# A change to a kernel

A Trainium2 kernel in raw Bass. Each change is traced through the code before it is run; then its result is given, and at the end why.

## The inputs

From the reference program:

~~~python
D_MODEL = 1024
BATCH = 1
SEQ = 256
DEPTH = 1
GRID_W = 64
Q_BLOCK = 128
ROPE_THETA = 10000.0
EPS = 1e-6
H_A = 8
QK_NOPE = 64
QK_ROPE = 32
V_DIM_A = 64
Q_LORA = 256
KV_LORA = 128
H_B = 8
KV_B = 2
HD_B = 64
D_FF = 4 * D_MODEL
PLE_DIM = 256
IN_SPLITS = [Q_LORA, KV_LORA + QK_ROPE, H_B * HD_B, KV_B * HD_B, KV_B * HD_B, D_MODEL, D_MODEL]
D_IN = sum(IN_SPLITS)
DEPTH_2 = 2
BLOCK_Q = 128
D_FF_2 = 2816
GLA_HEADS = 4
GLA_DK = 64
GLA_DV = 128
GLA_GATE_RANK = 16
GLA_GATE_NORMALIZER = 16.0
GLA_CHUNK = 64
FOX_HEADS = 8
FOX_DH = 64
DSA_HEADS = 16
DSA_DH = 64
DSA_LATENT = 256
IDX_HEADS = 8
IDX_DIM = 64
TOPK_MAX = 256
T5_BUCKETS = 32
T5_MAX_DIST = 128
N_EVEN = (DEPTH_2 + 1) // 2
N_ODD = DEPTH_2 // 2
EVEN_SIZES = (GLA_HEADS * GLA_DK, GLA_HEADS * GLA_DK, GLA_HEADS * GLA_DV, GLA_HEADS * GLA_DV, GLA_GATE_RANK,
              FOX_HEADS * FOX_DH, FOX_HEADS * FOX_DH, FOX_HEADS * FOX_DH, FOX_HEADS)
D_IN_EVEN = sum(EVEN_SIZES)
D_IN_ODD = sum(ODD_SIZES)
def setup_inputs(seed=0):
    out = dict(first_inputs(seed))
    for name, value in second_inputs(seed + 1).items():
        if name != "x":
            out[name + "_2"] = value
    return out
def setup_inputs(seed=0):
    import zlib
    import numpy as np
    out = dict(_drawn_inputs(seed))
    spreads = {}
    factors = {'g_mix': 3.051,
     'g_qa': 4.685,
     'g_kva': 3.415,
     'g_qn': 5.531,
     'g_kn': 4.638,
     'g_ple': 3.424,
     'gla_b_gate_2': 4.844,
     'gla_norm_g_2': 3.801,
     'mla_kv_norm_g_2': 7.814,
     'final_norm_g_2': 2.722}
    for name, (base, spread) in spreads.items():
        noise = np.random.default_rng([zlib.crc32(name.encode()), seed]).standard_normal(out[name].shape)
        drawn = base * np.exp(spread * noise) if base else spread * noise
        out[name] = __import__('jax').numpy.asarray(drawn.astype(out[name].dtype))
    for name, factor in factors.items():
        out[name] = (out[name] * factor).astype(out[name].dtype)
    return out
~~~

## The kernel

This version passes the check below. Parts that the changes do not touch are left out, as marked.

~~~python
from contextlib import ExitStack
import concourse.bass as bass
from concourse import mybir
import numpy as np
F = mybir.dt.float32
R = mybir.dt.float32r
ACT = mybir.ActivationFunctionType
ALU = mybir.AluOpType
AX = mybir.AxisListType
S = 256
D = 1024
CW = 2048
NRAW = 3
NHL = 4
EPS = 1e-6
NEG = -1e30
GONE = -3e38
H2 = 2816
def plan():
    out = []
    def cols(tag, w, k, c0, n, kts=None):
        out.append((tag, [(w, 128 * t, c0, n) for t in (kts or range(k))]))
# ... lines 23 to 28 stand in the diff
    cols("wqb", "w_qb", 2, 0, 768)
    cols("wkvb", "w_kvb", 1, 0, 1024)
    for g in range(8):
        cols(f"gate{g}", "w_in", 8, 1184 + 256 * g, 256)
# ... lines 33 to 56 stand in the diff
    for g in range(2):
        cols(f"go{g}", "even_in", 8, 1024 + 256 * g, 256)
    cols("qg", "even_in", 8, 0, 256)
    cols("kg", "even_in", 8, 256, 256)
    for n, c0 in (("qf", 1552), ("kf", 2064)):
# ... lines 62 to 69 stand in the diff
    cols("kwi", "odd_in", 8, 1792, 72)
    for g in range(2):
        cols(f"qi{g}", "odd_in", 8, 1280 + 256 * g, 256)
    for g in range(4):
# ... lines 74 to 81 stand in the diff
             cosA=(896, 64), sinA=(960, 64), cosB=(1024, 128), sinB=(1152, 128), hot=(1280, 512), sel=(1792, 1024),
             mhalf=(2816, 16))
NCONST = 2832
GAIN = dict(g_mix=(0, 8), g_qa=(8, 2), g_kva=(10, 1), g_mlp=(11, 8), g_ple=(19, 8), n00=(27, 8), n01=(35, 8),
            n02=(43, 8), n10=(51, 8), n11=(59, 8), n12=(67, 8), g_gla=(75, 1), g_ckv=(76, 2))
NGAIN = 78
def constants():
# ... lines 89 to 96 left out
    put("ident", np.eye(128))
    put("tri", le)
    put("ones", np.ones((128, 128)))
# ... lines 100 to 111 left out
    def tok(a):
# ... lines 113 to 127 left out
class Lane:
    def __init__(self, sem):
        self.sem, self.n, self.q, self.seen = sem, 0, [], {}
    def add(self, fn, after, mark=True):
        waits = []
        todo = list(after)
        while todo:
# ... lines 135 to 137 left out
            elif w is not None and self.seen.get(w[0].name, 0) < w[1]:
                self.seen[w[0].name] = w[1]
                waits.append(w)
        self.q.append((waits, fn, self.sem if mark else None, 1))
        if mark:
            self.n += 1
            return (self.sem, self.n)
        return None
    def dma(self, out, in_, sem, value, after):
        self.add(lambda e: e.dma_start(out, in_), after, mark=False)
        waits, fn, _, _ = self.q.pop()
        self.q.append((waits, fn, sem, 16))
        return (sem, value)
    def play(self, eng):
        for waits, fn, sem, by in self.q:
# ... lines 153 to 155 left out
            if sem is not None:
                ins.then_inc(sem, by)
def program(nc, W, XIN, PT_IN, CST, GNS, GQK, GFIN, GFIN2, GLAG, FOXB, T5, OUT):
    P = plan()
    with ExitStack() as ctx:
        def sb(name, shape, dt=F):
            return ctx.enter_context(nc.sbuf_tensor(name, shape, dt))
        def sem(name):
            return ctx.enter_context(nc.semaphore(name))
        ps = [ctx.enter_context(nc.psum_tensor(f"ps{i}", [128, 512], F)) for i in range(8)]
        raw = sb("raw", [128, NRAW, CW])
        whi = sb("whi", [128, NHL, CW], R)
        wlo = sb("wlo", [128, NHL, CW], R)
        X = sb("X", [128, 2, D])
        xn = sb("xn", [128, 2, D])
        xnf = xn[:, :, :].rearrange("p t d -> p (t d)")
        hh = sb("hh", [128, 8, S], R)
        hl = sb("hl", [128, 8, S], R)
        cst = sb("cst", [128, NCONST])
        gns = sb("gns", [128, NGAIN])
        pbuf = sb("pbuf", [128, 3, 512])
        ptb = sb("ptb", [128, 2, 512])
# ... lines 178 to 183 stand in the diff
        scratch = nc.dram_tensor("t5_rows", [16, 512], F, kind="Internal")
        PE, AC, VE, PO, SP = [Lane(sem(n)) for n in ("s_pe", "s_act", "s_dve", "s_pool", "s_sp")]
        s_raw = [sem(f"s_raw{i}") for i in range(NRAW)]
        s_in = sem("s_in")
        s_x = sem("s_x")
        s_misc = sem("s_misc")
        s_t5w = sem("s_t5w")
        s_bias = [sem(f"s_bias{i}") for i in range(3)]
        s_gf = sem("s_gf")
        s_out = sem("s_out")
        def C(name, rows=128):
            o, n = CONST[name]
            return cst[0:rows, o:o + n]
        def G(name):
            o, n = GAIN[name]
            return gns[:, o:o + n]
        def far(o, n):
            return fa[:, o:o + n]
        def rar(o, n):
            return ra[:, o:o + n]
        def vcopy(o, i, *w):
            return VE.add(lambda e: e.tensor_copy(o, i), w)
        def vtt(o, a, b, op, *w):
            return VE.add(lambda e: e.tensor_tensor(o, a, b, op), w)
        def vts(o, a, s1, s2, op0, op1, *w):
            if s2 is None:
                return VE.add(lambda e: e.tensor_scalar(o, a, s1, None, op0), w)
            return VE.add(lambda e: e.tensor_scalar(o, a, s1, s2, op0, op1), w)
        def vstt(o, a, s, b, op0, op1, *w):
            return VE.add(lambda e: e.scalar_tensor_tensor(out=o, in0=a, scalar=s, in1=b, op0=op0, op1=op1), w)
# ... lines 214 to 219 left out
        def act(o, i, f, *w, scale=1.0, bias=None, accum=None):
            if bias is None and accum is None:
                return AC.add(lambda e: e.activation(o, i, f, scale=scale), w)
            if accum is None:
                return AC.add(lambda e: e.activation(o, i, f, bias=bias, scale=scale), w)
            if bias is None:
                return AC.add(lambda e: e.activation(o, i, f, scale=scale, accum_out=accum), w)
            return AC.add(lambda e: e.activation(o, i, f, bias=bias, scale=scale, accum_out=accum), w)
        def ppow(o, a, n, *w):
            ex = C("mhalf")[:, 0:1].to_broadcast([128, n])
            return PO.add(lambda e: e.tensor_tensor(o, a, ex, ALU.pow), w)
        def mm(o, l, r, first, last, *w, mark=False):
            return PE.add(lambda e: e.matmul(o, l, r, start=first, stop=last, skip_group_check=True), w, mark)
        def tp(o, i, *w, mark=False):
            n = i.shape[0]
            ident = C("ident")[0:n, 0:n]
            return PE.add(lambda e: e.transpose(o, i, ident), w, mark)
        free = {b: [] for b in range(8)}
        def all_now():
            return [(l.sem, l.n) for l in (PE, AC, VE, PO) if l.n]
        loaded, ready, used = {}, {}, {}
        width = [sum(n for *_, n in pieces) for _, pieces in P]
        def load(i):
            if i < len(P):
                k = i % NRAW
                loaded[i] = SP.dma(raw[:, k, 0:width[i]], W[i, :, 0:width[i]], s_raw[k], 16 * (i // NRAW + 1),
                                   [ready.get(i - NRAW)])
        def split(i):
            if i < len(P):
                r, h, l = (a[:, i % n, 0:width[i]] for a, n in ((raw, NRAW), (whi, NHL), (wlo, NHL)))
                t = act(h, r, ACT.Copy, loaded[i], used.get(i - NHL))
                ready[i] = vtt(l, r, h.bitcast(F), ALU.subtract, t)
                load(i + NRAW)
        at = [0]
        def take(tag):
            i = at[0]
# ... lines 256 to 264 stand in the diff
            return mm(o, ll, rh, False, last, mark=mark)
        def gemm_b(tag, xh, xl, nk, wd, outs, *w):
            i = take(tag)
            s = i % NHL
            w = (ready[i],) + w
            for f, o in enumerate(outs):
                for k in range(nk):
                    c = k * wd + f * 128
                    t = mm3(o, whi[:, s, c:c + 128], wlo[:, s, c:c + 128], xh[:, k, :], xl[:, k, :],
                            k == 0, k == nk - 1, *w, mark=(f == len(outs) - 1 and k == nk - 1))
                    w = ()
            done(i, t)
            return t
        def gemm_a(tag, xh, xl, ks, wd, outs, first, last, *w):
            i = take(tag)
            s = i % NHL
            w = (ready[i],) + w
            for n, k in enumerate(ks):
                for t in range(2):
                    tk = slice(128 * t, 128 * t + 128)
                    for c, o in enumerate(outs[t]):
                        a = n * wd + c * 512
                        b = min(a + 512, (n + 1) * wd)
                        tok = mm3(o, xh[:, k, tk], xl[:, k, tk], whi[:, s, a:b], wlo[:, s, a:b],
                                  first and n == 0, last and n == len(ks) - 1, *w,
                                  mark=(n == len(ks) - 1 and t == 1 and c == len(outs[t]) - 1))
                        w = ()
            done(i, tok)
            return tok
        def wide_a(tag, xh, xl, banks, *w):
            outs = [[ps[b][:, :]] for b in banks]
            gemm_a(tag + ".0", xh, xl, range(4), 512, outs, True, False, *w, [free[b] for b in banks])
            return gemm_a(tag + ".1", xh, xl, range(4, 8), 512, outs, False, True)
        def norm_stat(src, d, junk, o, *w):
            ss = [act(junk(t), src(t), ACT.Square, *w, accum=st[:, t:t + 1]) for t in range(2)]
            m = vts(st[:, 2:4], st[:, 0:2], 1.0 / d, EPS, ALU.mult, ALU.add, *ss)
            return ppow(o, st[:, 2:4], 2, m)
        def norm_t(src, d, gain, oh, ol, *w, banks=(0, 1, 2, 3)):
            nk = d // 128
            r = norm_stat(src, d, lambda t: xn[:, t, 0:d], st[:, 4:6], *w)
            y = [vts(xn[:, t, 0:d], src(t), st[:, 4 + t:5 + t], None, ALU.mult, None, r) for t in range(2)]
            toks = []
            for k0 in range(0, nk, 2):
                b = banks[(k0 // 2) % len(banks)]
                kk = range(k0, min(k0 + 2, nk))
                for k in kk:
                    for t in range(2):
                        c = (k - k0) * 256 + t * 128
                        tr = tp(ps[b][:, c:c + 128], xn[:, t, k * 128:(k + 1) * 128], y, free[b],
                                mark=(k == kk[-1] and t == 1))
                hs = [act(oh[:, k, :], ps[b][:, (k - k0) * 256:(k - k0 + 1) * 256], ACT.Copy, tr, *w,
                          scale=gain[:, k:k + 1]) for k in kk]
                for k in kk:
                    lo = vstt(ol[:, k, :], ps[b][:, (k - k0) * 256:(k - k0 + 1) * 256], gain[:, k:k + 1],
                              oh[:, k, :].bitcast(F), ALU.mult, ALU.subtract, hs, *w)
# ... lines 320 to 335 stand in the diff
            off = (0, 128) if causal else (0, 256)
            kl = (128, 256) if causal else (256, 256)
            tot = off[1] + kl[1]
            s1, s2, p3, pt, pv, ex, pair = {}, {}, {}, {}, {}, {}, {}
            outs = []
            def scores(h):
                hd = heads[h]
                b = h % 3
                for t in range(2):
                    o = ps[b][:, off[t]:off[t] + kl[t]]
                    more = hd.get("more")
                    s1[h] = mm(o, hd["q"](t), hd["k"](kl[t]), True, more is None, *w, free[b],
                               mark=(t == 1 and more is None))
                    if more is not None:
                        s1[h] = mm(o, more(t)[0], more(t)[1], False, True, mark=(t == 1))
            def soft(h):
                hd = heads[h]
                b = h % 3
                sl = h % 3
                if hd.get("ev") is not None:
                    src = stt[:, h % 2, 0:tot]
                    e = hd["ev"](ps[b], src, s1[h], ex.get(h - 2))
                    free[b] = [e]
                else:
                    src = ps[b][:, 0:tot]
                    e = s1[h]
                c = 16 + 6 * (h % 8)
                nm, sm, rs = st[:, c:c + 2], st[:, c + 2:c + 4], st[:, c + 4:c + 6]
# ... lines 364 to 411 left out
        SPX = AC.dma(X[:, :, :], XIN.rearrange("(t p) d -> p t d", p=128), s_x, 16, [])
# ... lines 413 to 417 left out
        IN = (s_in, k)
# ... lines 419 to 422 left out
        n1 = norm_t(lambda t: X[:, t, :], D, G("g_mix"), hh, hl, SPX, IN)
# ... lines 424 to 437 left out
        for c, bs in ((0, (4, 5)), (1, (6, 7))):
# ... lines 439 to 443 left out
        t0 = gemm_a("z2", hh, hl, range(8), 160, [[ps[0][:, 0:160]], [ps[1][:, 0:160]]], True, True, free[0], free[1])
# ... lines 445 to 449 left out
        nck = norm_t(lambda t: z[:, t, 256:384], 128, G("g_kva"), ckh, ckl, zt, (PE.sem, PE.n), banks=(3,))
        outs = [[ps[4][:, :], ps[5][:, 0:256]], [ps[6][:, :], ps[7][:, 0:256]]]
        t0 = gemm_a("wqb", cqh, cql, range(2), 768, outs, True, True, ncq, [free[b] for b in (4, 5, 6, 7)])
# ... lines 453 to 517 left out
        free[0] = [y]
# ... lines 519 to 529 left out
        sq = tmp[:, 0:1280].rearrange("p (t c) -> p t c", t=2)
        toks = []
# ... lines 532 to 575 left out
        free[3] = [y]
# ... lines 577 to 590 left out
        now = all_now()
# ... lines 592 to 599 left out
        mt = []
        ma = far(4096, 2048).rearrange("p (s c) -> p s c", s=4)
        last_g = (PE.sem, PE.n)
        for c in range(2):
            toks = []
            for n, nm in enumerate(("oa", "ob")):
                i = take(f"{nm}{c}")
                s = i % NHL
                for f in range(4):
                    b = (4, 5)[f // 2] if n == 0 else (6, 7)[f // 2]
                    for k in range(4):
                        a = k * 512 + f * 128
                        t0 = mm3(ps[b][:, 256 * (f % 2):256 * (f % 2) + 256], whi[:, s, a:a + 128], wlo[:, s, a:a + 128],
                                 oh[:, 4 * n + k, :], ol[:, 4 * n + k, :], k == 0, k == 3, ready[i], at1, free[b],
                                 mark=(k == 3 and f % 2 == 1))
                    if f % 2:
                        toks.append(t0)
                done(i, t0)
            for f2 in range(2):
                fs = 4 * c + 2 * f2
                m1, m2 = ma[:, 2 * f2, :], ma[:, 2 * f2 + 1, :]
                a = vtt(m1, ps[4 + f2][:, :], sg[:, fs:fs + 2, :].rearrange("p a b -> p (a b)"), ALU.mult, toks[f2], gt, now, mt)
                b = vtt(m2, ps[6 + f2][:, :], sg[:, 8 + fs:10 + fs, :].rearrange("p a b -> p (a b)"), ALU.mult, toks[2 + f2])
                free[4 + f2], free[6 + f2] = [a], [b]
                a = vtt(m1, m1, m2, ALU.add, a, b)
# ... lines 625 to 710 stand in the diff
        glT = fa[0:17, 48:304]
        gk = far(304, 512).rearrange("p (t c) -> p t c", t=2)
        ga, ge = far(816, 512), far(1328, 512)
        lf = far(1840, 16).rearrange("p (t c) -> p t c", t=2)
        la, lb = far(1856, 16), far(1872, 16)
        vg = far(1888, 1024).rearrange("p (t c) -> p t c", t=2)
        go = far(2912, 1024)
# ... lines 718 to 727 left out
        nFT = fa[0:8, 10592:10848]
        Ft = far(10848, 16).rearrange("p (t c) -> p t c", t=2)
        mh = rar(0, 2048).rearrange("p (k c) -> p k c", k=8)
        ml = rar(2048, 2048).rearrange("p (k c) -> p k c", k=8)
        t0 = gemm_a("small", hh, hl, range(8), 24, [[ps[0][:, 0:24]], [ps[1][:, 0:24]]], True, True, nm, free[0], free[1])
# ... lines 733 to 741 left out
        free[2] = [g1]
        for t in range(2):
            t0 = mm(ps[3][:, 256 * t:256 * t + 256], glT[:, 128 * t:128 * t + 128], gw[:, :], True, True, g1, IN, free[3],
                    mark=(t == 1))
# ... lines 746 to 752 left out
        free[3] = [lg]
# ... lines 754 to 756 left out
        t0 = wide_a("vg", hh, hl, (4, 5))
# ... lines 758 to 772 left out
        free[2] = [y]
# ... lines 774 to 779 left out
        t0 = gemm_b("qg", hh, hl, 8, 256, [ps[0][:, 0:256], ps[0][:, 256:512]], free[0])
        yq = vstt(qd.rearrange("p r c -> p (r c)"), ps[0][:, :], 0.125, eG.rearrange("p r c -> p (r c)"),
                  ALU.mult, ALU.mult, t0, e1)
        free[0] = [yq]
        t0 = gemm_b("kg", hh, hl, 8, 256, [ps[1][:, 0:256], ps[1][:, 256:512]], free[1])
        yk = vtt(kdc.rearrange("p r c -> p (r c)"), ps[1][:, :], enG.rearrange("p r c -> p (r c)"), ALU.mult, t0, e2)
        ye = vtt(ke.rearrange("p r c -> p (r c)"), ps[1][:, :], eE.rearrange("p r c -> p (r c)"), ALU.mult, e3)
        free[1] = [ye]
        mm(ps[3][0:8, 0:256], lf[:, 0, :], cst[:, CONST["tri"][0]:CONST["tri"][0] + 256], True, False, lff, free[3])
        t0 = mm(ps[3][0:8, 128:256], lf[:, 1, :], C("tri"), False, True, mark=True)
        yf = vts(nFT, ps[3][0:8, 0:256], -1.0, None, ALU.mult, None, t0)
        free[3] = [yf]
        mm(ps[3][:, 0:8], C("tri"), lf[:, 0, :], True, True, free[3])
        mm(ps[3][:, 8:16], C("ones"), lf[:, 0, :], True, False)
        t0 = mm(ps[3][:, 8:16], C("tri"), lf[:, 1, :], False, True, mark=True)
        yF = vcopy(Ft, ps[3][:, 0:16].rearrange("p (t c) -> p t c", t=2), t0)
        free[3] = [yF]
# ... lines 797 to 805 left out
        ya = []
# ... lines 807 to 816 left out
        free[6] = [y]
# ... lines 818 to 830 left out
        gm = []
        og, ov = xnf[:, 0:1024].rearrange("p (s c) -> p s c", s=2), xnf[:, 1024:2048].rearrange("p (s c) -> p s c", s=2)
# ... lines 833 to 859 left out
        now = all_now()
# ... lines 861 to 863 left out
        ft = [now]
        for n, (nme, dst, sc) in enumerate((("qf", qf, 0.125), ("kf", kf, 1.0))):
            for g in range(2):
                b = 2 * n + g
                t0 = gemm_b(f"{nme}{g}", hh, hl, 8, 256, [ps[b][:, 0:256], ps[b][:, 256:512]], free[b])
                y = act(dst[:, 2 * g:2 * g + 2, :], ps[b][:, :].rearrange("p (h c) -> p h c", h=2), ACT.Copy, t0, now,
                        scale=sc)
                free[b] = [y]
                ft.append(y)
        t0 = wide_a("vf", hh, hl, (4, 5))
        for t in range(2):
            y = act(vf[:, t, :], ps[4 + t][:, :], ACT.Copy, t0, now)
            free[4 + t] = [y]
            ft.append(y)
        cm = C("cm")
        def head_f(h):
            lo = 64 * (h % 2)
            def ev(bank, src, t, w):
                vstt(src[:, 0:128], bank[:, 0:128], Ft[:, 0, h:h + 1], cm[:, 128:256], ALU.add, ALU.add, t, w)
                return vstt(src[:, 128:384], bank[:, 128:384], Ft[:, 1, h:h + 1], cm, ALU.add, ALU.add)
            return dict(q=lambda t: qf[lo:lo + 64, h // 2, 128 * t:128 * t + 128],
                        k=lambda n: kf[lo:lo + 64, h // 2, 0:n],
# ... lines 886 to 896 stand in the diff
        kT = far(2048, 2048).rearrange("p (k c) -> p k c", k=8)
        vv = far(4096, 2048).rearrange("p (t c) -> p t c", t=2)
        ck = far(6144, 512).rearrange("p (t c) -> p t c", t=2)
        qiT = far(6656, 1024).rearrange("p (k c) -> p k c", k=4)
        kiT = far(7680, 256)
        ki = far(7936, 256).rearrange("p (t c) -> p t c", t=2)
        wi = far(8192, 16).rearrange("p (t c) -> p t c", t=2)
# ... lines 904 to 907 left out
        top = [st[:, 200 + 8 * t:208 + 8 * t] for t in range(2)]
        bring = far(9360, 768).rearrange("p (s c) -> p s c", s=3)
        bsum = far(10128, 1152).rearrange("p (s c) -> p s c", s=3)
        t0 = mm(ps[0][0:16, :], t5s[:, :], C("hot", 32), True, True, IN, free[0], mark=True)
        y = vcopy(fa[0:16, 10592:11104], ps[0][0:16, :], t0, now)
        free[0] = [y]
        t5w = PO.dma(scratch.ap(), fa[0:16, 10592:11104], s_t5w, 16, [y])
        t0 = gemm_a("ckv", hh, hl, range(8), 256, [[ps[1][:, 0:256]], [ps[2][:, 0:256]]], True, True, nm, free[1], free[2])
        cy = []
        for t in range(2):
            y = act(ck[:, t, :], ps[1 + t][:, 0:256], ACT.Copy, t0, now)
            free[1 + t] = [y]
            cy.append(y)
        t0 = gemm_a("kwi", hh, hl, range(8), 72, [[ps[3][:, 0:72]], [ps[0][:, 0:72]]], True, True, free[3], free[0])
# ... lines 922 to 929 left out
        for g in range(2):
            t0 = gemm_b(f"qi{g}", hh, hl, 8, 256, [ps[1 + g][:, 0:256], ps[1 + g][:, 256:512]], free[1 + g])
            y = act(qiT[:, 2 * g:2 * g + 2, :], ps[1 + g][:, :].rearrange("p (h c) -> p h c", h=2), ACT.Copy, t0, now,
                    scale=0.125)
# ... lines 934 to 938 left out
        free[3] = [y]
# ... lines 940 to 944 left out
        av, rt = None, {}
# ... lines 946 to 999 left out
        t0 = gemm_a("uv", ch, cl, range(2), 1024, accs, True, True, [free[b] for b in range(4)])
# ... lines 1001 to 1009 left out
        def bias_load(h):
            k = h % 3
            src = bass.AP(sapp.tensor, 512 * h + 128, [[1, 128], [1, 256]])
            tk = PO.dma(bring[:, k, :], src, s_bias[k], 16 * (h // 3 + 1), [t5w, ba.get(h - 3), mk, uvt])
            for t in range(2):
# ... lines 1015 to 1017 left out
                ba[h] = PO.add(lambda e, o=o, back=back, m_=m_: e.tensor_tensor(o, back, m_, ALU.add),
                               [tk, mk, bu.get(h - 3)])
        def head_d(h):
            lo = 64 * (h % 2)
            def ev(bank, src, t, w):
                bu[h] = vtt(src, bank[:, 0:384], bsum[:, h % 3, :], ALU.add, t, w, ba[h])
                if h + 3 < 16:
                    bias_load(h + 3)
                return bu[h]
            return dict(q=lambda t: qT[lo:lo + 64, h // 2, 128 * t:128 * t + 128],
                        k=lambda n: kT[lo:lo + 64, h // 2, 0:n],
                        v=lambda k: vv[:, k, 64 * h:64 * h + 64], ev=ev)
# ... lines 1030 to 1044 stand in the diff
        def _(e):
            SP.play(e)
            e.wait_ge(*out)
            e.wait_ge(*t5w)
        @block.tensor
        def _(e):
            PE.play(e)
        @block.scalar
# ... lines 1053 to 1058 left out
        def _(e):
            PO.play(e)
def layout(inputs):
    a = {k: np.asarray(v) for k, v in inputs.items()}
    w = {n: a[n][0] for n in ("w_in", "w_qb", "w_kvb", "w_oa", "w_ob", "w_o", "w_up", "w_down", "w_ple_gate", "w_ple")}
    for layer in range(2):
        for half in range(2):
            w[f"ffn_in{layer}{half}"] = a["ffn_w_in_2"][layer, half]
            w[f"ffn_out{layer}{half}"] = a["ffn_w_out_2"][layer, half]
# ... lines 1068 to 1075 left out
        for name, r0, c0, n in pieces:
# ... lines 1077 to 1098 left out
def kernel(**inputs):
# ... lines 1100 to 1103 left out
    args = [nc.dram_tensor(n, a.shape, mybir.dt.from_np(a.dtype), kind="ExternalInput").ap() for n, a in arrays.items()]
    args.append(nc.dram_tensor("out_dram", (S, D), F, kind="ExternalOutput").ap())
# ... lines 1106 to 1108 left out
~~~

## The check

Each version is built for the chip and then run in the instruction-level simulator with its race detector on. The run must end, and the outputs must be finite and agree with the reference within bounds. A version can fail by a data race, a semaphore race, a deadlock, NaN or inf, wrong values, a read of memory that it has not written, or a refusal by the build. The simulator fills memory that was never written with NaN and refuses most reads of bytes that still belong to an earlier tile.

## Change 1, to the kernel above

~~~diff
--- before.py
+++ after.py
@@ -23,6 +23,18 @@
     def wide(tag, w, c0):
         for part in range(2):
             cols(f"{tag}.{part}", w, 8, c0, 512, range(4 * part, 4 * part + 4))
+    def halves(*tags):
+        for part in range(2):
+            for tag, w, c0 in tags:
+                cols(f"{tag}.{part}", w, 8, c0, 512, range(4 * part, 4 * part + 4))
+    def grouped(n, ups, tag, w):
+        for g in range(n):
+            for u, src, c0 in ups:
+                cols(f"{u}{g}", src, 8, c0 + 256 * g, 256)
+            if 1 <= g < n - 2:
+                cols(f"{tag}{g - 1}", w, 0, 0, 1024, (2 * g - 2, 2 * g - 1))
+        for g in range(n - 3, n):
+            cols(f"{tag}{g}", w, 0, 0, 1024, (2 * g, 2 * g + 1))
     wide("z0", "w_in", 0)
     wide("z1", "w_in", 512)
     cols("z2", "w_in", 8, 1024, 160)
@@ -33,24 +45,16 @@
     for c in range(2):
         cols(f"oa{c}", "w_oa", 4, 512 * c, 512)
         cols(f"ob{c}", "w_ob", 4, 512 * c, 512)
-    wide("o0", "w_o", 0)
-    wide("o1", "w_o", 512)
-    for g in range(17):
-        if g < 16:
-            cols(f"up{g}", "w_up", 8, 256 * g, 256)
-        if g >= 1:
-            cols(f"dn{g - 1}", "w_down", 0, 0, 1024, (2 * g - 2, 2 * g - 1))
+    halves(("o0", "w_o", 0), ("o1", "w_o", 512))
+    grouped(16, [("up", "w_up", 0)], "dn", "w_down")
+    cols("pg0.0", "w_ple_gate", 0, 0, 512, range(4))
+    cols("pg1.0", "w_ple_gate", 0, 512, 512, range(4))
+    cols("pg0.1", "w_ple_gate", 0, 0, 512, range(4, 8))
     cols("ple", "w_ple", 2, 0, 1024)
-    wide("pg0", "w_ple_gate", 0)
-    wide("pg1", "w_ple_gate", 512)
+    cols("pg1.1", "w_ple_gate", 0, 512, 512, range(4, 8))
     def ffn(layer, half):
         a, b = f"ffn_in{layer}{half}", f"ffn_out{layer}{half}"
-        for g in range(12):
-            if g < 11:
-                cols(f"fa{layer}{half}.{g}", a, 8, 256 * g, 256)
-                cols(f"fb{layer}{half}.{g}", a, 8, H2 + 256 * g, 256)
-            if g >= 1:
-                cols(f"fd{layer}{half}.{g - 1}", b, 0, 0, 1024, (2 * g - 2, 2 * g - 1))
+        grouped(11, [(f"fa{layer}{half}.", a, 0), (f"fb{layer}{half}.", a, H2)], f"fd{layer}{half}.", b)
     ffn(0, 0)
     out.append(("small", [("even_in", 128 * t, c, n) for t in range(8) for c, n in ((1536, 16), (3088, 8))]))
     wide("vg", "even_in", 512)
@@ -62,8 +66,7 @@
         for g in range(2):
             cols(f"{n}{g}", "even_in", 8, c0 + 256 * g, 256)
     wide("vf", "even_in", 2576)
-    wide("eo0", "even_out", 0)
-    wide("eo1", "even_out", 512)
+    halves(("eo0", "even_out", 0), ("eo1", "even_out", 512))
     ffn(0, 1)
     ffn(1, 0)
     cols("ckv", "odd_in", 8, 1024, 256)
@@ -74,8 +77,7 @@
         cols(f"q{g}", "odd_in", 8, 256 * g, 256)
     cols("uk", "w_ukT", 2, 0, 1024)
     cols("uv", "w_uv", 2, 0, 1024)
-    wide("oo0", "odd_out", 0)
-    wide("oo1", "odd_out", 512)
+    halves(("oo0", "odd_out", 0), ("oo1", "odd_out", 512))
     ffn(1, 1)
     return out
 CONST = dict(ident=(0, 128), tri=(128, 128), ones=(256, 128), tri64=(384, 128), m64=(512, 128), cm=(640, 256),
@@ -178,6 +180,7 @@
         ra = sb("ra", [128, 4096], R)
         fa = sb("fa", [128, 11456])
         st = sb("st", [128, 256])
+        rbb = sb("rbb", [128, 2, 256])
         gw = sb("gw", [17, 256])
         fb8 = sb("fb8", [128, 8])
         t5s = sb("t5s", [32, 16])
@@ -256,9 +259,16 @@
             assert P[i][0] == tag, (P[i][0], tag)
             at[0] += 1
             return i
-        def done(i, tok):
+        held = []
+        def done(i, tok, hold=False):
             used[i] = tok
-            split(i + NHL)
+            if hold:
+                held.append(i + NHL)
+            else:
+                split(i + NHL)
+        def release():
+            while held:
+                split(held.pop(0))
         def mm3(o, lh, ll, rh, rl, first, last, *w, mark=False):
             mm(o, lh, rh, first, False, *w)
             mm(o, lh, rl, False, False)
@@ -320,16 +330,121 @@
                 free[b] = [lo]
                 toks.append(lo)
             return toks
-        def residual(banks, scale, tok):
+        ACC = [[0, 1], [2, 3]]
+        accs = [[ps[b][:, :] for b in r] for r in ACC]
+        joins = [0]
+        junk = {}
+        def add_half(c, scale, tok):
             out = []
             for t in range(2):
-                for c in range(2):
-                    b = banks[t][c]
-                    xs = X[:, t, c * 512:(c + 1) * 512]
-                    r = vstt(xs, ps[b][:, :], scale, xs, ALU.mult, ALU.add, tok)
-                    free[b] = [r]
-                    out.append(r)
+                b = ACC[t][c]
+                xs = X[:, t, c * 512:(c + 1) * 512]
+                r = vstt(xs, ps[b][:, :], scale, xs, ALU.mult, ALU.add, tok)
+                free[b] = [r]
+                out.append(r)
             return out
+        def square_half(q, c, rt):
+            out = []
+            for t in range(2):
+                sl = slice(c * 512, (c + 1) * 512)
+                junk[t, c] = act(xn[:, t, sl], X[:, t, sl], ACT.Square, rt[t], junk.get((t, c)),
+                                 accum=st[:, q + 2 * c + t:q + 2 * c + t + 1])
+                out.append(junk[t, c])
+            return out
+        def turn_half(c, gain, rt):
+            toks = []
+            for p in range(2):
+                b = ACC[p][c]
+                for k in range(4 * c + 2 * p, 4 * c + 2 * p + 2):
+                    for t in range(2):
+                        o = (k % 2) * 256 + t * 128
+                        tr = tp(ps[b][:, o:o + 128], X[:, t, k * 128:(k + 1) * 128], rt, free[b],
+                                mark=(k % 2 == 1 and t == 1))
+                for k in range(4 * c + 2 * p, 4 * c + 2 * p + 2):
+                    src = ps[b][:, (k % 2) * 256:(k % 2 + 1) * 256]
+                    hi = act(hh[:, k, :], src, ACT.Copy, tr, scale=gain[:, k:k + 1])
+                    lo = vstt(hl[:, k, :], src, gain[:, k:k + 1], hh[:, k, :].bitcast(F), ALU.mult, ALU.subtract, hi)
+                    toks.append(lo)
+                free[b] = [lo]
+            return toks
+        def rms_inv(o, q, *w):
+            m = vtt(st[:, q + 4:q + 6], st[:, q:q + 2], st[:, q + 2:q + 4], ALU.add, *w)
+            m = vts(st[:, q + 4:q + 6], st[:, q + 4:q + 6], 1.0 / D, EPS, ALU.mult, ALU.add, m)
+            return ppow(o, st[:, q + 4:q + 6], 2, m)
+        def spread(r, tok, b):
+            dg = [vts(rbb[:, 1, 128 * t:128 * t + 128], C("ident"), r[:, t:t + 1], None, ALU.mult, None, tok,
+                      (PE.sem, PE.n)) for t in range(2)]
+            for t in range(2):
+                y = mm(ps[b][:, 128 * t:128 * t + 128], C("ones"), rbb[:, 1, 128 * t:128 * t + 128], True, True, dg,
+                       free[b], mark=(t == 1))
+            y = act(rbb[:, 0, :], ps[b][:, 0:256], ACT.Copy, y, all_now())
+            free[b] = [y]
+            return y
+        def join(c0, c1, scale, gain):
+            q = 128 + 16 * (joins[0] % 4)
+            joins[0] += 1
+            rt0 = add_half(0, scale, c0())
+            tok = c1[0]()
+            sq = square_half(q, 0, rt0)
+            n0 = turn_half(0, gain, rt0)
+            for f in c1[1:]:
+                tok = f()
+            rt1 = add_half(1, scale, tok)
+            sq += square_half(q, 1, rt1)
+            r = st[:, q + 6:q + 8]
+            rtok = rms_inv(r, q, sq)
+            def second():
+                n1 = turn_half(1, gain, rt1)
+                release()
+                return n1
+            return dict(x=rt0 + rt1, n0=n0, second=second, r=r, rtok=rtok)
+        def proj_halves(tag, xh, xl, *w):
+            for c in range(2):
+                gemm_a(f"{tag}{c}.0", xh, xl, range(4), 512, [[accs[0][c]], [accs[1][c]]], True, False, *w,
+                       [free[ACC[t][c]] for t in range(2)])
+            def c0():
+                return gemm_a(f"{tag}0.1", xh, xl, range(4, 8), 512, [[accs[0][0]], [accs[1][0]]], False, True)
+            i1 = []
+            def c1(ks):
+                def f():
+                    if not i1:
+                        i1.append(take(f"{tag}1.1"))
+                    i = i1[0]
+                    s = i % NHL
+                    for n in ks:
+                        for t in range(2):
+                            tk = slice(128 * t, 128 * t + 128)
+                            tok = mm3(accs[t][1], xh[:, 4 + n, tk], xl[:, 4 + n, tk], whi[:, s, 512 * n:512 * n + 512],
+                                      wlo[:, s, 512 * n:512 * n + 512], False, n == 3, ready[i],
+                                      mark=(n == ks[-1] and t == 1))
+                    if ks[-1] == 3:
+                        done(i, tok, hold=True)
+                    return tok
+                return f
+            return c0, [c1((0, 1)), c1((2, 3))]
+        def b_part(i, ks, outs, first, last, *w):
+            s = i % NHL
+            w = (ready[i],) + w
+            for f, o in enumerate(outs):
+                for k in ks:
+                    c = k * 256 + f * 128
+                    t = mm3(o, whi[:, s, c:c + 128], wlo[:, s, c:c + 128], hh[:, k, :], hl[:, k, :],
+                            first and f == 0 and k == ks[0], last and k == ks[-1], *w,
+                            mark=(f == 1 and k == ks[-1]))
+                    w = ()
+            return t
+        def opening(tags, banks, J):
+            ii = [take(t) for t in tags]
+            o = [[ps[b][:, 0:256], ps[b][:, 256:512]] for b in banks]
+            b_part(ii[0], range(4), o[0], True, False, J["n0"], free[banks[0]])
+            n1 = J["second"]()
+            b_part(ii[1], range(4), o[1], True, False, free[banks[1]])
+            ta = b_part(ii[0], range(4, 8), o[0], False, True, n1)
+            done(ii[0], ta)
+            rbt = spread(J["r"], J["rtok"], 0)
+            tb = b_part(ii[1], range(4, 8), o[1], False, True)
+            done(ii[1], tb)
+            return ta, tb, rbt
         def attention(heads, causal, oh, ol, *w):
             n = len(heads)
             stt = xnf[:, 0:1024].rearrange("p (s c) -> p s c", s=2)
@@ -625,86 +740,179 @@
                 hv = hh[:, fs:fs + 2, :].rearrange("p a b -> p (a b)")
                 b = act(hv, m1, ACT.Copy, a, last_g)
                 mt.append(vtt(hl[:, fs:fs + 2, :].rearrange("p a b -> p (a b)"), m1, hv.bitcast(F), ALU.subtract, b))
-        wide_a("o0", hh, hl, (0, 2), mt)
-        t0 = wide_a("o1", hh, hl, (1, 3))
-        xr = residual([[0, 1], [2, 3]], 1.0, t0)
-        ACC = [[0, 1], [2, 3]]
-        def grouped(n_groups, first, second):
-            for g in range(n_groups + 1):
-                if g < n_groups:
-                    first(g)
-                if g >= 1:
-                    second(g - 1)
-        uh = rar(0, 1024).rearrange("p (s c) -> p s c", s=2)
-        ul = rar(1024, 1024).rearrange("p (s c) -> p s c", s=2)
+        c0, c1 = proj_halves("o", hh, hl, mt)
+        J = join(c0, c1, 1.0, G("g_mlp"))
+        uh = rar(0, 1536).rearrange("p (s c) -> p s c", s=3)
+        ul = rar(1536, 1536).rearrange("p (s c) -> p s c", s=3)
         fr = far(0, 1024).rearrange("p (s c) -> p s c", s=2)
         fu = far(1024, 1024).rearrange("p (s c) -> p s c", s=2)
-        accs = [[ps[b][:, :] for b in r] for r in ACC]
-        nm = norm_t(lambda t: X[:, t, :], D, G("g_mlp"), hh, hl, xr, (PE.sem, PE.n), banks=(4, 5, 6, 7))
-        now = all_now()
+        rbc = rbb[:, 0, :].unsqueeze(1).to_broadcast([128, 2, 256])
         ud, ut = {}, {}
-        def down(tag, g, n_groups):
-            u2 = [uh[:, g % 2, :].rearrange("p (k c) -> p k c", k=2), ul[:, g % 2, :].rearrange("p (k c) -> p k c", k=2)]
-            ud[g] = gemm_a(f"{tag}{g}", u2[0], u2[1], range(2), 1024, accs, g == 0, g == n_groups - 1, ut[g],
-                           [free[b] for b in range(4)])
-        def up1(g):
+        def two(a):
+            return a.rearrange("p (h c) -> p h c", h=2)
+        def u_split(g, y):
+            s, s3 = g % 2, g % 3
+            a = act(uh[:, s3, :], fu[:, s, :], ACT.Copy, y, ud.get(g - 3))
+            ut[g] = vtt(ul[:, s3, :], fu[:, s, :], uh[:, s3, :].bitcast(F), ALU.subtract, a)
+        def down(i, g, cs, first, last):
+            s = i % NHL
+            u2 = [a[:, g % 3, :].rearrange("p (k c) -> p k c", k=2) for a in (uh, ul)]
+            w = (ready[i], ut[g], [free[b] for b in range(4)] if first else None)
+            for k in range(2):
+                for t in range(2):
+                    tk = slice(128 * t, 128 * t + 128)
+                    for c in cs:
+                        a = k * 1024 + c * 512
+                        tok = mm3(accs[t][c], u2[0][:, k, tk], u2[1][:, k, tk], whi[:, s, a:a + 512],
+                                  wlo[:, s, a:a + 512], first and k == 0, last and k == 1, *w,
+                                  mark=(k == 1 and t == 1 and c == cs[-1]))
+                        w = ()
+            ud[g] = tok
+            return tok
+        def layer_body(n, J, open_, up, tag):
+            ud.clear()
+            ut.clear()
+            g0 = open_()
+            for g in range(n):
+                if g >= g0:
+                    up(g)
+                if 1 <= g < n - 2:
+                    i = take(f"{tag}{g - 1}")
+                    done(i, down(i, g - 1, (0, 1), g == 1, False))
+            ii = {}
+            def c0():
+                for g in range(n - 3, n):
+                    ii[g] = take(f"{tag}{g}")
+                    tok = down(ii[g], g, (0,), False, g == n - 1)
+                return tok
+            def c1(g):
+                def f():
+                    tok = down(ii[g], g, (1,), False, g == n - 1)
+                    done(ii[g], tok, hold=(g > n - 3))
+                    return tok
+                return f
+            return c0, [c1(g) for g in range(n - 3, n)]
+        def up1_end(g, t0, now, rbt):
             b = 4 + g % 4
             s = g % 2
-            t0 = gemm_b(f"up{g}", hh, hl, 8, 256, [ps[b][:, 0:256], ps[b][:, 256:512]], nm, free[b])
-            y = act(fr[:, s, :], ps[b][:, :], ACT.Relu, t0, now, ut.get(g - 2))
+            y = vstt(two(fr[:, s, :]), two(ps[b][:, :]), 0.0, rbc, ALU.max, ALU.mult, t0, now, rbt, ut.get(g - 2))
             free[b] = [y]
-            y = vtt(fu[:, s, :], fr[:, s, :], fr[:, s, :], ALU.mult, y)
-            a = act(uh[:, s, :], fu[:, s, :], ACT.Copy, y, ud.get(g - 2))
-            ut[g] = vtt(ul[:, s, :], fu[:, s, :], uh[:, s, :].bitcast(F), ALU.subtract, a)
-        grouped(16, up1, lambda g: down("dn", g, 16))
-        xr = residual(ACC, 1.0, ud[15])
-        nm = norm_t(lambda t: X[:, t, :], D, G("g_ple"), hh, hl, xr, (PE.sem, PE.n), banks=(4, 5, 6, 7))
+            u_split(g, act(fu[:, s, :], fr[:, s, :], ACT.Square, y, ut.get(g - 2)))
+        def mlp(J):
+            now = all_now()
+            rbt = None
+            def open_():
+                nonlocal rbt
+                ta, tb, rbt = opening(("up0", "up1"), (4, 5), J)
+                up1_end(0, ta, now, rbt)
+                up1_end(1, tb, now, rbt)
+                return 2
+            def up(g):
+                b = 4 + g % 4
+                t0 = gemm_b(f"up{g}", hh, hl, 8, 256, [ps[b][:, 0:256], ps[b][:, 256:512]], free[b])
+                up1_end(g, t0, now, rbt)
+            return layer_body(16, J, open_, up, "dn")
+        c0, c1 = mlp(J)
+        J = join(c0, c1, 1.0, G("g_ple"))
         now = all_now()
         pf = far(2048, 512).rearrange("p (k c) -> p k c", k=2)
         pd = PO.dma(pf, PT_IN.rearrange("(k p) c -> p k c", p=128), s_misc, 16, now)
         gf = far(4096, 1024)
         gfd = PO.dma(gf, GFIN.partition_broadcast(128), s_gf, 16, now)
-        ph = rar(0, 512).rearrange("p (k c) -> p k c", k=2)
-        pl = rar(512, 512).rearrange("p (k c) -> p k c", k=2)
+        ph = rar(3072, 512).rearrange("p (k c) -> p k c", k=2)
+        pl = rar(3584, 512).rearrange("p (k c) -> p k c", k=2)
+        gs = far(0, 2048).rearrange("p (t d) -> p t d", t=2)
+        q = 128 + 16 * (joins[0] % 4)
+        joins[0] += 1
+        PG = [[4, 6], [5, 7]]
+        def pg(c, part, *w):
+            o = [[ps[PG[t][c]][:, :]] for t in range(2)]
+            return gemm_a(f"pg{c}.{part}", hh, hl, range(4 * part, 4 * part + 4), 512, o, part == 0, part == 1, *w,
+                          [free[PG[t][c]] for t in range(2)] if part == 0 else None)
+        pg(0, 0, J["n0"])
+        n1 = J["second"]()
         a = act(ph, pf, ACT.Copy, pd)
         pt0 = vtt(pl, pf, ph.bitcast(F), ALU.subtract, a)
+        pg(1, 0)
+        tg = [pg(0, 1, n1)]
         t0 = gemm_a("ple", ph, pl, range(2), 1024, accs, True, True, pt0, [free[b] for b in range(4)])
-        gs = far(0, 2048).rearrange("p (t d) -> p t d", t=2)
-        xr = []
-        for c in range(2):
-            bs = (4, 5) if c == 0 else (6, 7)
-            t1 = wide_a(f"pg{c}", hh, hl, bs, nm)
+        def ple_half(c, tg):
+            out = []
             for t in range(2):
                 sl = slice(512 * c, 512 * c + 512)
-                y = act(gs[:, t, sl], ps[bs[t]][:, :], ACT.Sigmoid, t1, now)
-                free[bs[t]] = [y]
+                y = act(gs[:, t, sl], ps[PG[t][c]][:, :], ACT.Sigmoid, tg, now, J["rtok"], scale=J["r"][:, t:t + 1])
+                free[PG[t][c]] = [y]
                 y = vtt(gs[:, t, sl], ps[ACC[t][c]][:, :], gs[:, t, sl], ALU.mult, y, t0)
                 free[ACC[t][c]] = [y]
-                xr.append(vtt(X[:, t, sl], X[:, t, sl], gs[:, t, sl], ALU.add, y))
-        def final_norm(gd, dst, *w):
-            r = norm_stat(lambda t: X[:, t, :], D, lambda t: xn[:, t, :], st[:, 4:6], *w)
-            return [vstt(dst[:, t, :], X[:, t, :], st[:, 4 + t:5 + t], gf, ALU.mult, ALU.mult, r, gd) for t in range(2)]
-        xr = final_norm(gfd, X, xr)
-        def swiglu(layer, half, gain, *w):
-            nm = norm_t(lambda t: X[:, t, :], D, G(gain), hh, hl, *w, (PE.sem, PE.n), banks=(4, 5, 6, 7))
+                y = vtt(X[:, t, sl], X[:, t, sl], gs[:, t, sl], ALU.add, y, J["x"], n1)
+                junk[t, c] = act(xn[:, t, sl], X[:, t, sl], ACT.Square, y, junk.get((t, c)),
+                                 accum=st[:, q + 2 * c + t:q + 2 * c + t + 1])
+                out.append(vtt(X[:, t, sl], X[:, t, sl], gf[:, sl], ALU.mult, junk[t, c], gfd))
+            return out
+        rt0 = ple_half(0, tg)
+        i = take("pg1.1")
+        s = i % NHL
+        for n in range(4):
+            if n == 2:
+                sq = square_half(q + 8, 0, rt0)
+                n0 = turn_half(0, G("n00"), rt0)
+            for t in range(2):
+                tk = slice(128 * t, 128 * t + 128)
+                tok = mm3(ps[PG[t][1]][:, :], hh[:, 4 + n, tk], hl[:, 4 + n, tk], whi[:, s, 512 * n:512 * n + 512],
+                          wlo[:, s, 512 * n:512 * n + 512], False, n == 3, ready[i], mark=(n == 3 and t == 1))
+        done(i, tok, hold=True)
+        rt1 = ple_half(1, tok)
+        sq += square_half(q + 8, 1, rt1)
+        r1, r12 = st[:, q + 6:q + 8], st[:, q + 14:q + 16]
+        r1t = rms_inv(r1, q, sq)
+        a = vtt(st[:, q + 4:q + 6], r1, r1, ALU.mult, r1t)
+        m = vtt(st[:, q + 12:q + 14], st[:, q + 8:q + 10], st[:, q + 10:q + 12], ALU.add, sq)
+        m = vtt(st[:, q + 12:q + 14], st[:, q + 12:q + 14], st[:, q + 4:q + 6], ALU.mult, a, m)
+        m = vts(st[:, q + 12:q + 14], st[:, q + 12:q + 14], 1.0 / D, EPS, ALU.mult, ALU.add, m)
+        m = ppow(r12, st[:, q + 12:q + 14], 2, m)
+        m = vtt(r12, r12, r1, ALU.mult, m)
+        def second():
+            n1 = turn_half(1, G("n00"), rt1)
+            release()
+            return n1
+        J = dict(n0=n0, second=second, r=r12, rtok=m)
+        def swiglu(layer, half, J):
             now = all_now()
-            ud.clear()
-            ut.clear()
+            rbt = None
+            a, b = f"fa{layer}{half}.", f"fb{layer}{half}."
+            def end_a(g, ta):
+                s = g % 2
+                bk = 4 + 2 * s
+                y = vtt(two(fr[:, s, :]), two(ps[bk][:, :]), rbc, ALU.mult, ta, rbt, now, ut.get(g - 2))
+                free[bk] = [y]
+                return act(fr[:, s, :], fr[:, s, :], ACT.Silu, y)
+            def end_b(g, ya, tb):
+                s = g % 2
+                bk = 5 + 2 * s
+                y = vtt(two(fu[:, s, :]), two(ps[bk][:, :]), rbc, ALU.mult, tb, rbt, now, ut.get(g - 2))
+                free[bk] = [y]
+                u_split(g, vtt(fu[:, s, :], fu[:, s, :], fr[:, s, :], ALU.mult, y, ya))
+            def open_():
+                nonlocal rbt
+                ta, tb, rbt = opening((a + "0", b + "0"), (4, 5), J)
+                end_b(0, end_a(0, ta), tb)
+                return 1
             def up(g):
-                s = g % 2
-                b = 4 + 2 * s
-                o = [[ps[b + j][:, 0:256], ps[b + j][:, 256:512]] for j in range(2)]
-                ta = gemm_b(f"fa{layer}{half}.{g}", hh, hl, 8, 256, o[0], nm, free[b])
-                y = act(fr[:, s, :], ps[b][:, :], ACT.Silu, ta, now, ut.get(g - 2))
-                free[b] = [y]
-                tb = gemm_b(f"fb{layer}{half}.{g}", hh, hl, 8, 256, o[1], free[b + 1])
-                y = vtt(fu[:, s, :], fr[:, s, :], ps[b + 1][:, :], ALU.mult, y, tb)
-                free[b + 1] = [y]
-                a = act(uh[:, s, :], fu[:, s, :], ACT.Copy, y, ud.get(g - 2))
-                ut[g] = vtt(ul[:, s, :], fu[:, s, :], uh[:, s, :].bitcast(F), ALU.subtract, a)
-            grouped(11, up, lambda g: down(f"fd{layer}{half}.", g, 11))
-            return residual(ACC, 0.5, ud[10])
-        xr = swiglu(0, 0, "n00", xr)
+                bk = 4 + 2 * (g % 2)
+                o = [[ps[bk + j][:, 0:256], ps[bk + j][:, 256:512]] for j in range(2)]
+                ya = end_a(g, gemm_b(f"{a}{g}", hh, hl, 8, 256, o[0], free[bk]))
+                end_b(g, ya, gemm_b(f"{b}{g}", hh, hl, 8, 256, o[1], free[bk + 1]))
+            return layer_body(11, J, open_, up, f"fd{layer}{half}.")
+        c0, c1 = swiglu(0, 0, J)
+        xs = [vts(X[:, t, :], X[:, t, :], r1[:, t:t + 1], None, ALU.mult, None, (PE.sem, PE.n), sq) for t in range(2)]
+        def plain_join(c0, c1, scale, *w):
+            xr = add_half(0, scale, [c0(), *w])
+            for f in c1:
+                tok = f()
+            xr += add_half(1, scale, tok)
+            release()
+            return xr
+        xr = plain_join(c0, c1, 0.5, xs)
         nm = norm_t(lambda t: X[:, t, :], D, G("n01"), hh, hl, xr, (PE.sem, PE.n), banks=(4, 5, 6, 7))
         now = all_now()
         sm_ = far(0, 48).rearrange("p (t c) -> p t c", t=2)
@@ -886,11 +1094,12 @@
                         v=lambda k: vf[:, k, 64 * h:64 * h + 64],
                         more=lambda t: (C("sel", 8)[:, 128 * h:128 * h + 128], nFT[:, 0:128 + 128 * t]), ev=ev)
         at2 = attention([head_f(h) for h in range(8)], True, lambda j: mh[:, 4 + j, :], lambda j: ml[:, 4 + j, :], ft)
-        wide_a("eo0", mh, ml, (0, 2), gm, at2)
-        t0 = wide_a("eo1", mh, ml, (1, 3))
-        xr = residual(ACC, 1.0, t0)
-        xr = swiglu(0, 1, "n02", xr)
-        xr = swiglu(1, 0, "n10", xr)
+        c0, c1 = proj_halves("eo", mh, ml, gm, at2)
+        J = join(c0, c1, 1.0, G("n02"))
+        c0, c1 = swiglu(0, 1, J)
+        J = join(c0, c1, 0.5, G("n10"))
+        c0, c1 = swiglu(1, 0, J)
+        xr = plain_join(c0, c1, 0.5)
         nm = norm_t(lambda t: X[:, t, :], D, G("n11"), hh, hl, xr, (PE.sem, PE.n), banks=(4, 5, 6, 7))
         now = all_now()
         qT = far(0, 2048).rearrange("p (k c) -> p k c", k=8)
@@ -1030,15 +1239,23 @@
         for h in range(3):
             bias_load(h)
         at3 = attention([head_d(h) for h in range(16)], True, lambda j: mh[:, j, :], lambda j: ml[:, j, :], dt, uvt)
-        wide_a("oo0", mh, ml, (0, 2), at3)
-        t0 = wide_a("oo1", mh, ml, (1, 3))
-        xr = residual(ACC, 1.0, t0)
-        now = all_now()
-        xr = swiglu(1, 1, "n12", xr)
-        now = all_now()
-        gfd = PO.dma(gf, GFIN2.partition_broadcast(128), s_gf, 32, now)
-        xr = final_norm(gfd, X, xr)
-        out = SP.dma(OUT.rearrange("(t p) d -> p t d", p=128), X[:, :, :], s_out, 16, xr)
+        c0, c1 = proj_halves("oo", mh, ml, at3)
+        J = join(c0, c1, 1.0, G("n12"))
+        c0, c1 = swiglu(1, 1, J)
+        gfd = PO.dma(gf, GFIN2.partition_broadcast(128), s_gf, 32, all_now())
+        q = 128 + 16 * (joins[0] % 4)
+        rt0 = add_half(0, 0.5, c0())
+        sq = square_half(q, 0, rt0)
+        for f in c1:
+            tok = f()
+        rt1 = add_half(1, 0.5, tok)
+        sq += square_half(q, 1, rt1)
+        r = st[:, q + 6:q + 8]
+        rt = rms_inv(r, q, sq)
+        ov = OUT.rearrange("(t p) d -> p t d", p=128)
+        for t in range(2):
+            y = vstt(X[:, t, :], X[:, t, :], r[:, t:t + 1], gf, ALU.mult, ALU.mult, rt, gfd)
+            out = SP.dma(ov[:, t, :], X[:, t, :], s_out, 16 * t + 16, [y])
         assert at[0] == len(P)
         block = ctx.enter_context(nc.Block())
         @block.sync
~~~

### Trace

1. Hunks in order.
- `plan`: `halves` and `grouped` reorder the weight tiles; pg and ple are interleaved.
- New SBUF `rbb` [128,2,256].
- `done(hold=)`, `held` and `release` postpone splits.
- `residual` goes. `add_half`, `square_half`, `turn_half`, `rms_inv`, `spread`, `join`, `proj_halves`, `b_part` and `opening` arrive. They touch banks 0 to 5, `st[128:192]`, `xn`, `hh`, `hl`, `X`.
- `uh`/`ul` get three slots. `down` takes column halves, and `layer_body`, `mlp`, PLE and `swiglu` are rewritten.
- The three projections use `proj_halves`; the tail sends two output DMAs on `s_out`.

2. Space. Bytes per partition: raw 24576, whi and wlo 65536, X, xn, hh, hl 32768, cst 11328, gns 312, pbuf 6144, ptb 4096, ra 16384, fa 45824, st 1024, gw 1024, fb8 and t5s 96. The sum is 209112; rbb adds 2048, giving 211160. The Trainium skill's SBUF page gives about 208 KiB usable. It fits, by about 1,700 bytes.

3. Does the plan order match `take`? For n=16 the plan is up0, up1, dn0, up2, dn1, ..., up13, dn12, up14, up15, dn13, dn14, dn15. `open_` takes up0 and up1 and returns 2. Trip g=1 takes only dn0, g=2 takes up2 and dn1, g=13 takes up13 and dn12, g=14 and 15 take ups. `c0` then takes 13, 14, 15. For n=11, `open_` takes a0 and b0 and returns 1; g=1 gives a1, b1, dn0; g=8 gives dn7; `c0` takes 8, 9, 10. `halves` gives o0.0, o1.0, o0.1, o1.1, the order of `proj_halves`. All agree.

4. Can `ready[i]` be missing under `hold`? Let dn13 be i. `c1` frees dn13 at once (`hold=(g > n - 3)`), so i+4 is split; i+5 and i+6 are held. The next layer takes i+3 (split by up15) and i+4. `second()` releases i+5 and i+6 before `done(ii[0])` splits i+7. For `proj_halves` only the last tile is held, and up0, up1 are i+1, i+2, already split.

5. PLE is the odd one: `pg(0, 0)` calls `done` without hold, so split(i+7) precedes the release of i+5 and i+6. `loaded[i+7]` exists, pushed by split(i+4). SP then queues load(i+10) ahead of load(i+8). Load(i+10) waits for `ready[i+7]`, which needs pg0.0, which needs i+3 and n0, both earlier. No cycle. Raw slots stay in order per semaphore, as i+7 and i+10 share one. pg1.1 is i+7, pg0.1 is i+5, ple is i+6: all split before use. pg1.1 is held and released by the next `second`.

6. PSUM start flags in `b_part`: only f=0, k=ks[0] starts. That clears the whole bank, so f=1 on columns 256:512 overwrites on its first write and accumulates later. Nothing else enters banks 4 and 5 until the second part. In `spread` two starting matmuls share bank 0, but the second clears bits, not data, and nothing accumulates afterwards.

7. Is `hh` overwritten while read? `c1` for "o" reads `hh[:, 4 + n]`, that is 4 to 7. `turn_half(0)` writes 0 to 3 after `tr`, a PE token later than the .0 reads. `turn_half(1)` writes 4 to 7 after transposes issued behind all of `c1`. In PLE the n==2 turn writes 0 to 3 while only 6 and 7 remain to be read. The wait on `tr` closes this.

8. Banks in `join`: `add_half(0)` reads 0 and 2 while `c1` writes 1 and 3. `turn_half(0)` uses 0 and 2 behind `free`; `turn_half(1)` uses 1 and 3. `spread` waits `free[0]`, and the first `down` waits `free[0..3]`, including the spread copy.

9. Inside `turn_half`, hi(k) runs on ScalarE and lo(k) on VectorE, from one bank. hi(k+1) waits only for `tr`, so it may read columns 256:512 while lo(k) reads 0:256. `norm_t` makes lo wait for every entry of `hs`, which excludes that overlap. The Trainium skill's PSUM page says two reading engines on one bank and quadrant at once raise PSUM_COLLISION. No byte is written here, so as a memory race these are two reads; it is a bank conflict only if the detector counts read against read. This stays open as the largest risk.

10. `uh` slots: g%3 with `ud.get(g - 3)`. up15 waits ud[12], set in trip 13. Tiles 13, 14, 15 sit in slots 1, 2, 0 together, so both `c0` and `c1` find them. Across layers the first write follows an instruction that waited `now`, traced after `c1`; that also covers `mh`, which overlaps `uh` in the eo and oo cases.

11. `rbb`: `spread` writes slot 1 after `(PE.sem, PE.n)`, and slot 0 after `all_now()`, so earlier readers are finished. ones.T times diag(r) gives r by token on every partition; up outputs have tokens on columns, so `rbc` is the right factor. relu times r, squared, equals the normalised form. In PLE tokens are partitions, and `scale=J["r"][:, t:t + 1]` is right.

12. `X` and PLE: `ple_half` squares X for r1, then multiplies by gf after `junk[t, c]`. r12 is r1 times rsqrt(mean((X gf)²) r1² + eps), matching two norms in a row. `xs` scales X by r1 after `(PE.sem, PE.n)` and `sq`, and `plain_join` passes xs into the first `add_half`; add_half(1) follows on the same engine having seen those tokens. r1 lives at st 166:168; the eo join takes 176, so nothing overwrites it before xs.

13. `xn` junk writes follow rt and the earlier junk; later `norm_t` waits VectorE tokens newer than `rms_inv`, which waited `sq`. Left-out lines might use st[128:192]; that cannot be read here.

14. Tail: two DMAs give `s_out` 16 each, and only 32 is waited for, so neither can stand in for the other. gf is reloaded after `all_now()`, and s_gf reaches 32 as before. `release` is not called, but the held indices lie beyond `len(P)`.

15. Weighing: tiles, semaphores, slots and arithmetic close. The riskiest access is the unserialised ScalarE and VectorE read of one bank in `turn_half`; as bytes, `tr` orders the writer ahead of both and `free[b] = [lo]` orders the next one. The forecast is a pass, with a bank conflict the likeliest failure.

Verdict before the run: it passes the check (chance of passing: 66 in 100).

### Result

The version failed with a data race.

~~~text
PsumBankConflict: PSUM bank conflict (core 0): DVE READ(ps0) and the earlier Activation READ(ps0) both use PSUM bank 0, partitions 0-31, and nothing orders them: the earlier instruction is Activation instruction #137 and engine DVE is only synchronized with Activation instructions through #136.
Prior Instruction I-10438 : ACT Activation out=[dt.float32r@hh_set+256:[[2048, 128], [1, 256]]] in=[dt.float32@ps0_set+256:[[512, 128], [1, 256]], 0, dt.float32@gns_set+12:[[78, 128], [1, 1]], 0] func=ActivationFunctionType.Copy  update:S[s_act]++1
Current Instruction I-12112 : DVE TensorScalarPtr wait:S[s_act]>=135 out=[dt.float32r@hl_set:[[2048, 128], [1, 256]]] in=[dt.float32@ps0_set:[[512, 128], [1, 256]], dt.float32@gns_set+11:[[78, 128], [1, 1]], dt.float32@hh_set:[[2048, 128], [1, 256]]] op0=AluOpType.mult reverse0=False op1=AluOpType.subtract reverse1=False apply_transpose=False is_tensor_scalar_addr=False is_scalar_tensor_tensor=True is_tensor_tensor_scan=False negate_second_output=False  update:S[s_dve]++1
~~~

## Trying a fix

Step 9 found it: in `turn_half`, Activation #137 reads `ps0` columns 256:512 for k=1, while the DVE read of columns 0:256 for k=0 is ordered only through #136. Each `lo` must wait for both `hi` tokens of its bank, as `norm_t` does.

~~~diff
--- before.py
+++ after.py
@@ -356,4 +356,5 @@
             for p in range(2):
                 b = ACC[p][c]
+                hs = []
                 for k in range(4 * c + 2 * p, 4 * c + 2 * p + 2):
                     for t in range(2):
@@ -364,5 +365,8 @@
                     src = ps[b][:, (k % 2) * 256:(k % 2 + 1) * 256]
                     hi = act(hh[:, k, :], src, ACT.Copy, tr, scale=gain[:, k:k + 1])
-                    lo = vstt(hl[:, k, :], src, gain[:, k:k + 1], hh[:, k, :].bitcast(F), ALU.mult, ALU.subtract, hi)
+                    hs.append(hi)
+                for k in range(4 * c + 2 * p, 4 * c + 2 * p + 2):
+                    src = ps[b][:, (k % 2) * 256:(k % 2 + 1) * 256]
+                    lo = vstt(hl[:, k, :], src, gain[:, k:k + 1], hh[:, k, :].bitcast(F), ALU.mult, ALU.subtract, hs)
                     toks.append(lo)
                 free[b] = [lo]
~~~

Both ScalarE reads of a bank now finish before either VectorE read starts, and the next transposes still wait for the last `lo`. Neither `hi` waits for a `lo`, so no cycle arises, and no buffer or semaphore count changes. `spread`, `ple_half` and the up epilogues show no second reader on a bank. What remains is a fault the early stop hid, in left-out uses of `st` or in the reordered splits, or values outside the bounds. A pass is likely. Chance of passing: 82 in 100.

The patched version passed the check.

The pass bears out the cause, and the patch cures the fault: in all `turn_half` calls each VectorE read follows both ScalarE reads of its bank. The patched version was not run on a chip. "Each `lo` must wait for both" is too strong: making the second `hi` wait for the first `lo` would also order the pair. The only overlap that the patch removes is the conflict itself.

## Why change 1 failed

The deciding rule is in the Trainium skill's PSUM page: two engines may not use one bank and quadrant at once, reads against reads included, and disjoint columns do not help. Before the change, `norm_t` handed all of `hs` to each `lo`, so no ScalarE read of the bank was left open.

A run on a chip would be at risk: the page reports `PSUM_COLLISION`, with mostly wrong data for colliding readers, when a ScalarE read and a VectorE read overlapped on one bank and quadrant. This kernel was not run there.

The trace in hindsight. Step 9 reached the exact pair and then failed to close it: "it is a bank conflict only if the detector counts read against read. This stays open". It had just cited the PSUM page's statement that such reads raise the error. The check's printed list does not name a bank conflict, but that statement was reason enough to count the pair as a fault. Step 15 instead spoke of ordering "as bytes", although the unit is bank and quadrant.

The printed waits are enough to settle the case: the order is missing in the first `turn_half` call on every schedule, so a failure should have been forecast. Of the deciding steps, 2, 3, 4 and 12 hold on a recount.

To carry over. When a PSUM evacuation split between ScalarE and VectorE is rewritten as a per-slice loop, check that each VectorE read is ordered, one way or the other, against every ScalarE read of the same bank and quadrant, even of other columns and even one that a later pass of the loop issues; two reads on one bank and quadrant count as a conflict.
